# A change to a kernel

A Trainium2 kernel in Tile for eight cores. Each change is traced through the code before it is run; then its result is given, and at the end why.

## The inputs

From the reference program:

~~~python
D_MODEL = 1024
BATCH = 1
SEQ = 1024
DEPTH = 2
N_META = 16
BLOCK = 128
WINDOW = 128
A_HEADS = 8
A_KV_HEADS = 2
A_HEAD_DIM = 64
A_WIDTH = A_HEADS * A_HEAD_DIM
B_HEADS = 8
B_NOPE_DIM = 64
B_ROPE_DIM = 32
B_V_DIM = 64
B_WIDTH = B_HEADS * B_V_DIM
Q_LORA_RANK = 256
KV_LORA_RANK = 128
MIX_WIDTH = A_WIDTH + B_WIDTH
IN_SIZES = (A_WIDTH, A_KV_HEADS * A_HEAD_DIM, A_KV_HEADS * A_HEAD_DIM, A_WIDTH,
            Q_LORA_RANK, KV_LORA_RANK, B_ROPE_DIM, B_WIDTH)
IN_WIDTH = 2 * A_WIDTH + 2 * A_KV_HEADS * A_HEAD_DIM + Q_LORA_RANK + KV_LORA_RANK + B_ROPE_DIM + B_WIDTH
N_BUCKETS = 32
MAX_DISTANCE = 128
ROPE_THETA = 10000.0
EPS = 1e-6
kernel_name = "hymba_swa_mla_hybrid_encoder"
_drawn_inputs = setup_float32
def setup_float32(seed: int = 0) -> dict:
    key = jax.random.key(0)
    ks = jax.random.split(key, 16)
    f32 = jnp.float32
    nrm = lambda k, s, sc: jax.random.normal(k, s, f32) * sc
    gain = lambda k, s: 1.0 + 0.1 * jax.random.normal(k, s, f32)
    return {
        "x": nrm(ks[0], (BATCH, SEQ, D_MODEL), 1.0),
        "meta_tokens": nrm(ks[1], (N_META, D_MODEL), 1.0),
        "rel_bias_table": nrm(ks[2], (N_BUCKETS, A_HEADS), 0.5),
        "norm_in": gain(ks[3], (DEPTH, D_MODEL)),
        "w_in": nrm(ks[4], (DEPTH, D_MODEL, IN_WIDTH), D_MODEL ** -0.5),
        "sink_a": nrm(ks[5], (DEPTH, A_HEADS), 0.5),
        "norm_q_lat": gain(ks[6], (DEPTH, Q_LORA_RANK)),
        "w_uq": nrm(ks[7], (DEPTH, Q_LORA_RANK, B_HEADS * (B_NOPE_DIM + B_ROPE_DIM)), Q_LORA_RANK ** -0.5),
        "norm_kv_lat": gain(ks[8], (DEPTH, KV_LORA_RANK)),
        "w_ukv": nrm(ks[9], (DEPTH, KV_LORA_RANK, B_HEADS * (B_NOPE_DIM + B_V_DIM)), KV_LORA_RANK ** -0.5),
        "norm_out_a": gain(ks[10], (DEPTH, A_WIDTH)),
        "norm_out_b": gain(ks[11], (DEPTH, B_WIDTH)),
        "w_out": nrm(ks[12], (DEPTH, MIX_WIDTH, D_MODEL), MIX_WIDTH ** -0.5),
        "norm_final": gain(ks[13], (D_MODEL,)),
    }
def setup_float32(seed=0):
    import zlib
    import numpy as np
    out = dict(_drawn_inputs(seed))
    spreads = {}
    factors = {'sink_a': 8.0}
    for name, (base, spread) in spreads.items():
        noise = np.random.default_rng([zlib.crc32(name.encode()), seed]).standard_normal(out[name].shape)
        drawn = base * np.exp(spread * noise) if base else spread * noise
        out[name] = __import__('jax').numpy.asarray(drawn.astype(out[name].dtype))
    for name, factor in factors.items():
        out[name] = (out[name] * factor).astype(out[name].dtype)
    return out
def setup_inputs():
    return {k: jnp.asarray(v).astype(jnp.bfloat16) for k, v in setup_float32(0).items()}
~~~

## The kernel

This version passes the check below. Parts that the changes do not touch are left out, as marked.

~~~python
import numpy as np
import ml_dtypes
import concourse.bass as bass
from concourse import mybir
from concourse.replica_groups import dma_engine_bitmask_d2d, dma_engine_bitmask_pcie, get_cc_xor_peer_info
BF = mybir.dt.bfloat16
F32 = mybir.dt.float32
I32 = mybir.dt.int32
ET = mybir.EngineType
AF = mybir.ActivationFunctionType
OP = mybir.AluOpType
AX = mybir.AxisListType
# ... lines 13 to 18 left out
NVEC = SEG3 + 256
# ... lines 20 to 64 left out
def _to_rank0(arm, rank):
    to = get_cc_xor_peer_info(arm.logical - arm.logical % 8 + rank, rank, node_id_4=arm.node_id_4)
# ... lines 67 to 70 left out
class Op:
    def __init__(self, ways, deps, new, use, at, tail):
        self.ways, self.deps, self.new, self.use, self.at, self.tail = ways, list(deps), new, use, at, tail
        self.end = None
class Order:
# ... lines 76 to 79 left out
    def op(self, eng, dur, fn, deps=(), new=None, use=(), at=0, tail=0, alt=None):
        o = Op([(eng, dur, fn)] + ([alt] if alt else []), deps, new, use, at, tail)
        self.ops.append(o)
        for k in tuple(use) + ((new[0],) if new else ()):
            self.users.setdefault(k, []).append(o)
        return o
    def emit(self, o, way, end=0.0):
        if o.new:
            self.tiles[o.new[0]] = self.alloc(o.new[1])
            self.queue[o.new[1]].append(o.new[0])
        way[2]()
        o.eng, o.end = way[0], end
    def now(self, *ops):
        for o in ops:
            self.emit(o, o.ways[0])
    @staticmethod
    def lat(a, b):
        if b == "IF":
            return 700
        if a == "NET":
            return 550
        if b == "NET":
            return 350
        return 200 if a == "PE" and b != "PE" else 0 if a == b else 130
    def run(self):
        todo = [o for o in self.ops if o.end is None]
        prio = {}
        after = {}
        for o in self.ops:
            for d in o.deps:
# ... lines 110 to 116 stand in the diff
        free = {"PE": 0, "ACT": 0, "DVE": 0, "POOL": 0, "NET": 0, "SP": 0, "IF": 0}
        mm = 0
        while todo:
            best = []
            for o in todo:
                if any(d.end is None for d in o.deps):
                    continue
                prev = []
                if o.new:
                    q = self.queue[o.new[1]]
                    nb = self.BUFS[o.new[1]]
                    if len(q) >= nb:
                        prev = self.users[q[-nb]]
                        if any(u.end is None for u in prev):
                            continue
                for w in o.ways:
                    t = max([free[w[0]], o.at] + [d.end + self.lat(d.eng, w[0]) for d in list(o.deps) + prev])
                    best.append((t, t + w[1], o, w))
            if not best:
                num = {id(o): i for i, o in enumerate(self.ops)}
                print("STUCK", {t: [(k, [u.end for u in self.users[k]]) for k in q[-4:]] for t, q in self.queue.items()}, free)
                for o in todo[:400]:
                    nm = [k for k, v in self.users.items() if o in v]
                    print(num[id(o)], o.ways[0][0], nm, [ (num[id(d)], [k for k, v in self.users.items() if d in v], d.ways[0][0]) for d in o.deps if d.end is None])
            first = min(b[0] for b in best)
            t, end, o, w = max((b for b in best if b[0] <= first + 60), key=lambda b: (prio[b[2]], -b[1]))
# ... lines 143 to 147 left out
            if w[0] != "IF" and pe > free["PE"] + 350 and t >= free["PE"] + 300 and all(u.end is not None and u.end < free["PE"] for u in slots):
# ... lines 149 to 151 left out
                self.emit(d, d.ways[0], free["PE"] + 265)
# ... lines 153 to 161 left out
def kernel(tc, ins, outs):
# ... lines 163 to 165 left out
    with ExitStack() as ctx:
# ... lines 167 to 173 left out
        drp = ctx.enter_context(tc.tile_pool(name="drp", bufs=1, space=bass.MemoryType.DRAM))
# ... lines 175 to 229 left out
        def after(insts, other):
# ... lines 231 to 296 left out
        lim = cst.tile([1, 1], F32, name="lim")
        nc.gpsimd.memset(lim[:], 55.0 ** 2)
        nc.gpsimd.memset(VA[:, 0:8, 64:128], 1.0)
        nc.gpsimd.memset(VA[:, 8, :], 0.0)
        nc.gpsimd.memset(VA[0:16, 8, 64:128], 1.0)
        gall = cst.tile([128, 22], F32, name="gall")
        gam = cst.tile([128, 2, 8], BF, name="gam")
        def small_weights():
            g2 = PS("pa")
            nc.tensor.matmul(g2[:, 0:22], lhsT=gr2[:], rhs=ident[0:22, 0:22], start=True, stop=True)
            nc.scalar.copy(gall[:], g2[:, 0:22])
            for l in range(2):
                wuq[l] = cst.tile([128, 2, 128], BF, name=f"wuq{l}")
                wukv[l] = cst.tile([128, 128], BF, name=f"wukv{l}")
            scale_weights(0)
        def scale_weights(l):
            gq_ = gall[:, 0:4].rearrange("p (l k) -> p l k", l=2)
            nc.gpsimd.tensor_scalar_mul(wukv[l][:], wukv_raw[:, l], gall[:, 4 + l:5 + l])
            for k in range(2):
                nc.gpsimd.tensor_scalar_mul(wuq[l][:, k, 0:96], wuq_raw[:, l, k, :], gq_[:, l, k:k + 1])
            nc.gpsimd.tensor_copy(wuq[l][:, :, 96:112], wuq[l][:, :, 80:96])
            nc.gpsimd.tensor_copy(wuq[l][:, :, 112:128], wuq[l][:, :, 64:80])
            if l == 0:
                return
            for part in range(2):
                nc.gpsimd.tensor_copy(gam[:, :, part * 4:part * 4 + 4],
                                      gall[:, 6 + part * 8:14 + part * 8].rearrange("p (l k) -> p l k", l=2))
        bias = cst.tile([128, 8, 402], BF, name="bias")
        biasm = cst.tile([8, 2, 146], BF, name="biasm")
        def bias_tables(vec_d, vec):
            d = [nc.sync.dma_start(out=vec_d[:], in_=vec[:])]
            vt = vec_d[:, :].tensor
            def toep(off, np_, width):
                return bass.AP(vt, off, [[1, np_], [NVEC, 8], [1, width]])
            off_meta = (SEG2 - 143) - ((pid_s >= 1) + (pid_s >= 2)) * 128
            d.append(nc.sync.dma_start(out=bias[:, :, 16:400], in_=toep(SEG2, 128, 384)))
            d.append(nc.sync.dma_start(out=bias[:, :, 0:16], in_=toep(off_meta, 128, 16)))
            for hh in range(4):
                off = (SEG2 + 254 + hh * NVEC) - pid_s * 2
                d.append(nc.sync.dma_start(out=biasm[hh * 2:hh * 2 + 2, :, 0:144], in_=bass.AP(vt, off, [[1, 2], [4 * NVEC, 2], [1, 144]])))
            return d[1:]
        def rsq(out_ap, in_ap, scale, tmp, eps=EPS):
            nc.scalar.activation(tmp, in_ap, AF.Ln, bias=eps, scale=scale)
            nc.scalar.activation(out_ap, tmp, AF.Exp, scale=-0.5)
        grp = ((0, 3), (3, 6), (6, 8))
        def front(sch, l, u, sq, us, sqs, get, at=(0, 0, 0)):
# ... lines 343 to 349 left out
            def blocks(key, tag, js, lhs, rhs, deps):
                ops = []
                for g, (k0, k1) in enumerate(grp):
# ... lines 353 to 357 left out
                    ops.append(op("PE", 67 * len(js) * (k1 - k0), fn, deps=(deps[g] if isinstance(deps[g], list) else [deps[g]]) + ops[-1:], new=(key, tag) if g == 0 else None,
                                  use=() if g == 0 else (key,), at=at[g]))
# ... lines 360 to 362 left out
            pR = blocks(f"fR{l}", "pa", (0,), lambda k, j: wA[l][:, k, 320:448], u, [[get["swap"], pM[0]]] * 3)
# ... lines 364 to 367 left out
            e1 = op("DVE", 200, lambda: nc.vector.tensor_scalar(ee[:], psM()[:, 0:130], EPS / 1024, EPS * EPS, op0=OP.mult, op1=OP.add),
# ... lines 369 to 378 left out
            def root(v, key, n):
                a = op("DVE", 204, lambda: nc.vector.scalar_tensor_tensor(v[:], tile[key][:, 0:130], 1.0 / 256, ee[:], op0=OP.mult, op1=OP.add),
# ... lines 381 to 384 left out
            k1 = op("DVE", 204, lambda: nc.vector.tensor_tensor(csr[64:128], ropek[64:128], r[64:128], op=OP.mult), deps=[r2])
            k2 = op("DVE", 204, lambda: nc.vector.tensor_tensor(krt[64:128], tile[f"fR{l}"][64:128, 0:130], csr[64:128], op=OP.mult),
                    deps=[k1, pR], use=(f"fR{l}",))
            k3 = op("DVE", 204, lambda: nc.vector.tensor_tensor(kr[64:96], krt[64:96], krt[96:128], op=OP.add), deps=[k2])
            k4 = op("DVE", 204, lambda: nc.vector.tensor_tensor(kr[96:128], krt[64:96], krt[96:128], op=OP.add), deps=[k2])
            mK = op("DVE", 204, lambda: nc.vector.tensor_tensor(mine[:, 2], psC()[:, 260:390], vK[:], op=OP.mult), deps=[xK], use=(f"fC{l}",))
            def mq():
                st["sent"] = nc.vector.tensor_tensor(mine[:, 0:2], psC()[:, 0:260].rearrange("p (a t) -> p a t", t=130),
                                                     vQ[:].unsqueeze(1).broadcast_to([128, 2, 130]), op=OP.mult)
            mQ = op("DVE", 340, mq, deps=[xQ], use=(f"fC{l}",))
            def send(name, key, dst, src):
                def fn():
                    b = get["b"]
                    sem = dict(zip(("s1", "s2", "s3", "s4", "s5"), b["cc"].sems))[name]
                    st[name] = st.get(name, 0) + b["cc"].remote_dma_broadcast_einops(dst(b), src, remote_sem=sem, repeat="R p f -> S p R f")
                return fn
            bK = op("POOL", 60, send("s1", "GK", lambda b: b["GK"][:], mine[:, 2]), deps=[mK, get["open"]], tail=9000)
            bR = op("POOL", 60, send("s1", "KA", lambda b: b["KA"][64:128], kr[64:128, :]), deps=[bK, k3, k4], tail=9000)
            bQ = op("POOL", 60, send("s5", "GQ", lambda b: b["GQ"][:], mine[:, 0:2].rearrange("p a t -> p (a t)")), deps=[bR, mQ], tail=6000)
            pK = blocks(f"fK{l}", "ps", (0, 1), lambda k, j: wB[l][:, k, j * 128:(j + 1) * 128], u, [pC, pC, pC])
            m2 = op("DVE", 340, lambda: nc.vector.tensor_tensor(mine2[:], tile[f"fK{l}"][:, 0:260].rearrange("p (a t) -> p a t", t=130),
                                                                r[:].unsqueeze(1).broadcast_to([128, 2, 130]), op=OP.mult), deps=[pK, r2], use=(f"fK{l}",))
            bV = op("POOL", 60, send("s2", "KV", lambda b: KV[:, 1:9], mine2[:].rearrange("p a t -> p (a t)")), deps=[bQ, m2], tail=3000)
# ... lines 408 to 410 left out
        def layer(l, last, sch, st, get):
            T = 128 if last else 130
            op, tile = sch.op, sch.tiles
            b = get["b"]
# ... lines 415 to 425 left out
            for g0 in (0, 2):
                pj = []
                for j in range(2):
                    def qa(g0=g0, j=j):
                        for k in range(8):
                            nc.tensor.matmul(tile[f"qa{g0}"][:, j * T:(j + 1) * T],
                                             lhsT=wC[l][:, k, (g0 + j) * 128:(g0 + j + 1) * 128],
                                             rhs=u[:, k, 0:T], start=(k == 0), stop=(k == 7))
                    pj.append(op("PE", 536, qa, deps=pj[-1:] + (st["us"] if not last else []), new=(f"qa{g0}", "pa") if j == 0 else None,
                                 use=() if j == 0 else (f"qa{g0}",), at=0 if last else 7900))
                dv = []
                for par in range(2):
                    pr = slice(par * 64, par * 64 + 64)
                    dv.append(op("DVE", 340, lambda g0=g0, par=par, pr=pr: get.update(qa=nc.vector.tensor_tensor(
                        QA[g0 * 32:g0 * 32 + 64, g0 * 2:g0 * 2 + 4].rearrange("p (j e) t -> p j e t", e=2)[:, :, par, 0:T],
                        tile[f"qa{g0}"][pr, 0:2 * T].rearrange("p (a t) -> p a t", t=T),
                        r8[pr, 0:T].unsqueeze(1).broadcast_to([64, 2, T]), op=OP.mult)), deps=pj + ([] if last else [st["r8o"]]), use=(f"qa{g0}",)))
                qas[g0 // 2] = dv
            masks = []
            if not last:
                get["wload"] = [get["tbl"](qas[0][0:1])]
                for i, c0 in enumerate((16, 272)):
                    masks.append(op("DVE", 700, lambda i=i, c0=c0: nc.vector.tensor_scalar_add(
                        bias[:, :, c0:c0 + 128], bias[:, :, c0:c0 + 128], edge[:, i:i + 1]), deps=get["wload"], at=get["at_bias"]))
            YG = w1.tile([128, 8, T], BF, name="YG", tag="YG")
            ysq = w1.tile([128, 8, T], BF, name="ysq", tag="ysq")
            ry = w1.tile([128, 2, T], F32, name="ry", tag="ry")
            tmy = w1.tile([128, 2, T], F32, name="tmy", tag="tmy")
            z = w1.tile([128, 8, T], BF, name="z", tag="z")
            ez = w1.tile([128, 8, T], F32, name="ez", tag="ez")
            gate = w1.tile([128, 8, T], BF, name="gate", tag="gate")
            def gates(part, at):
                w0 = part * 4
                zs, mms = [], []
                for g0, n in ((w0, 3), (w0 + 3, 1)):
                    key = f"gate{g0}"
                    def mm(j, key=key, g0=g0):
                        c = (g0 + j) % 4 * 128
                        for k in range(8):
                            nc.tensor.matmul(tile[key][:, j * T:(j + 1) * T], lhsT=(wE if part else wD)[l][:, k, c:c + 128], rhs=u[:, k, 0:T],
                                             start=(k == 0), stop=(k == 7))
                    ms = []
                    for j in range(n):
                        ms.append(op("PE", 540, lambda j=j, mm=mm: mm(j), deps=ms[:1] + (st["us"] if not last else []) + get.get("wload", []), new=(key, "pa") if j == 0 else None,
                                     use=() if j == 0 else (key,), at=at))
                    mms += ms
                    zs.append(op("DVE", 160 + 105 * n, lambda key=key, g0=g0, n=n: nc.vector.tensor_tensor(
                        z[:, g0:g0 + n, :], tile[key][:, 0:n * T].rearrange("p (a t) -> p a t", t=T),
                        r[:, 0:T].unsqueeze(1).broadcast_to([128, n, T]), op=OP.mult), deps=ms, use=(key,)))
                c = slice(w0, w0 + 4)
                cl = op("DVE", 340, lambda: nc.vector.tensor_scalar_max(ez[:, c], z[:, c], -80.0), deps=zs)
                zg = op("POOL", 1010, lambda: nc.gpsimd.tensor_tensor(
                    z[:, c], z[:, c], gam[:, l, c].unsqueeze(2).broadcast_to([128, 4, T]), op=OP.mult), deps=[cl])
                e1 = op("ACT", 527, lambda: nc.scalar.activation(ez[:, c], ez[:, c], AF.Exp, scale=-1.0), deps=[cl])
                e2 = op("ACT", 527, lambda: nc.scalar.activation(ez[:, c], ez[:, c], AF.Ln, bias=1.0), deps=[e1])
                e3 = op("ACT", 527, lambda: nc.scalar.activation(gate[:, c], ez[:, c], AF.Exp, scale=-1.0), deps=[e2])
                gm_ = op("DVE", 340, lambda: nc.vector.tensor_tensor(gate[:, c], gate[:, c], z[:, c], op=OP.mult), deps=[e3, zg], tail=7000)
                return mms, zs, [cl, zg, e1, e2, e3, gm_]
            gm = w1.tile([128, 16], BF, name="gm", tag="gm")
            gmo = op("POOL", 137, lambda: nc.gpsimd.tensor_copy(gm[:].rearrange("p (a t) -> p a t", t=2), GK[:, :, 128:130]), deps=[netK])
            kas, qbs = [], []
            for i, (g0, g1) in enumerate(grp):
                n = g1 - g0
                def pk(i=i, g0=g0, g1=g1, n=n):
                    nc.tensor.matmul(tile[f"k{i}"][:, 0:n * 130], lhsT=wukv[l][:], rhs=GK[:, g0:g1, :], start=True, stop=True)
                def pq(i=i, g0=g0, g1=g1, n=n):
                    for k in range(2):
                        nc.tensor.matmul(tile[f"q{i}"][:, 0:n * 130], lhsT=wuq[l][:, k, :], rhs=GQ[:, g0:g1, k * 130:(k + 1) * 130],
                                         start=(k == 0), stop=(k == 1))
                k_ = op("PE", 67 * n, pk, deps=[netK] + get.get("wts", []), new=(f"k{i}", "ps"))
                d, a = ((lambda cp: lambda i=i, g0=g0, g1=g1, n=n: cp(
                    KA[0:64, g0:g1, :], tile[f"k{i}"][0:64, 0:n * 130].rearrange("p (a t) -> p a t", t=130)))(cp_)
                    for cp_ in (nc.vector.tensor_copy, nc.scalar.copy))
                kas.append(op("ACT", 54 + 107 * n, a, deps=[k_], use=(f"k{i}",), alt=("DVE", 60 + 136 * n, d)))
                q_ = op("PE", 134 * n, pq, deps=[netQ] + get.get("wts", []), new=(f"q{i}", "ps"))
                q1 = op("DVE", 68 + 136 * n, lambda i=i, g0=g0, g1=g1, n=n: nc.vector.tensor_tensor(
                    QB[64:128, g0:g1, :], tile[f"q{i}"][64:128, 0:n * 130].rearrange("p (a t) -> p a t", t=130), ropeq[64:128, g0:g1, :],
                    op=OP.mult), deps=[q_], use=(f"q{i}",))
# ... lines 504 to 506 left out
                qbs.append(q2)
# ... lines 508 to 510 left out
            v0 = op("PE", 272, vv, deps=[netK] + get.get("wts", []), new=("vv", "pa"))
# ... lines 512 to 517 left out
            kmo = op("POOL", 137, lambda: nc.gpsimd.tensor_copy(KMt[:, 0:16].rearrange("p (a t) -> p a t", t=2), KA[:, :, 128:130]), deps=kas)
            qmo = None
            if not last:
                qmo = op("POOL", 137, lambda: nc.gpsimd.tensor_copy(qm[:].rearrange("p (a t) -> p a t", t=2), QB[:, :, 128:130]), deps=qbs)
# ... lines 522 to 527 left out
            sk = op("DVE", 610, lambda: nc.vector.tensor_tensor(sqb[0:96, 0], kf, kf, op=OP.mult), deps=kas)
            sq_ = op("DVE", 620, lambda: nc.vector.tensor_tensor(sqb[:, 1], qf, qf, op=OP.mult), deps=qbs)
# ... lines 530 to 538 left out
            n2 = op("DVE", 85, lambda: nc.vector.tensor_reduce(mx[:], tile["nrm"][0:104, 0:20].rearrange("p (a t) -> p a t", a=2), axis=AX.X, op=OP.max),
                    deps=[n1], use=("nrm",))
            n3 = op("PE", 110, turn, deps=[n2], new=("mxt", "pa"))
            n4 = op("DVE", 281, lambda: nc.vector.tensor_reduce(big[:], tile["mxt"][0:1, 0:208].rearrange("p (a t) -> p a t", a=2), axis=AX.X, op=OP.max),
                    deps=[n3], use=("mxt",))
            fl = op("DVE", 130, lambda: nc.vector.scalar_tensor_tensor(flag[:], big[:, 0:1], big[:, 1:2], lim[:], op0=OP.mult, op1=OP.is_gt), deps=[n4])
# ... lines 545 to 552 left out
            kbo = op("POOL", 580, lambda: band(kband, 0), deps=[netV])
            sno = op("POOL", 130, lambda: nc.gpsimd.tensor_copy(bias[:, :, 400:401], snk_b[:, l, :].unsqueeze(2)), at=get["at_bias"])
            vbo = op("POOL", 580, lambda: band(vband, 130), deps=[netV])
            mops = {}
            if not last:
                mops["q"] = op("POOL", 137, lambda: nc.gpsimd.tensor_copy(QM[:].rearrange("p k (a t) -> p (k a) t", t=2), QA[:, :, 128:130]),
                               deps=qas[0] + qas[1])
                mops["k"] = op("POOL", 367, lambda: band0(km, 0), deps=[netV])
                mops["v"] = op("POOL", 367, lambda: band0(vm, 130), deps=[netV])
                mops["s"] = op("POOL", 125, lambda: nc.gpsimd.tensor_copy(biasm[:, :, 144:145], snkm_b[:, l, :].unsqueeze(2)), at=get["at_bias"])
# ... lines 563 to 565 left out
            def unsafe_path():
                unsafe = nc.values_load(flag[0:1, 0:1], engines=(ET.PE, ET.Activation, ET.DVE))
                with tc.If(unsafe != 0):
# ... lines 569 to 579 left out
                    for t in range(8 if last else 9):
# ... lines 581 to 590 left out
                        nc.tensor.matmul(ps[:, 0:nq], lhsT=nm[0:nq].broadcast_to([nq, 128]), rhs=ident[0:nq, 0:nq], start=True, stop=True)
                        nc.scalar.copy(row, ps[96:97, 0:nq])
                    for c in range(2):
# ... lines 594 to 607 left out
                        nc.vector.tensor_tensor(YN[:, 2 * c:2 * c + 2, :], p3[:, :, 0:64], rc[:].unsqueeze(2).broadcast_to([128, 2, 64]), op=OP.mult)
            Fs, Ss, br = [], {}, []
            def latent():
                Vs, Es = {}, {}
                kg = (0, 0, 0, 1, 1, 1, 2, 2)
                for c in range(4):
                    for p in range(5):
# ... lines 615 to 624 left out
                                PTs[c] = wk.tile([128, 9, 256], BF, name="PT", tag="PT")
                            nc.scalar.activation(PTs[c][:, js[0]:js[0] + n, :], tile[key][:, 0:n * 256].rearrange("p (a t) -> p a t", t=256),
                                                 AF.Exp)
                        def v_(c=c, js=js):
                            for j in js:
                                for i in range(2):
                                    nc.tensor.matmul(tile[f"v{c}"][:, i * 65:i * 65 + 65], lhsT=PTs[c][:, j, i * 128:(i + 1) * 128],
                                                     rhs=VA[:, j, 0:65], start=(j == 0 and i == 0), stop=(j == 8), skip_group_check=True)
                        so = op("PE", 131 * n, s_, new=(key, "ps"),
                                deps=([Es[c, p - 1].deps[0]] if p else [Es[c - 1, 4].deps[0]] if c else [])
                                + [qbs[kg[2 * c]], qbs[kg[2 * c + 1]]] + ([kmo] if p == 4 else [kas[kg[js[-1]]]]) + [netK] + br)
                        Ss[c, p] = so
                        Es[c, p] = op("ACT", 50 + 214 * n, e_, deps=[so] + ([Es[c, p - 1]] if p else [Es[c - 1, 4]] if c else [])
                                      + ([Vs[c - 2, 4]] if c > 1 and p == 0 else []), use=(key,))
                        Vs[c, p] = op("PE", 66 * n, v_, deps=[Es[c, p], vam if p == 4 else vao] + ([Vs[c, p - 1]] if p else []),
                                      new=(f"v{c}", "pv") if p == 0 else None, use=(f"v{c}",) if p else ())
                    def f_(c=c):
                        p3 = tile[f"v{c}"][:, 0:130].rearrange("p (a t) -> p a t", t=65)
                        rc = wk.tile([128, 2], F32, name="rc", tag="rc")
# ... lines 644 to 650 stand in the diff
                PTq = w1.tile([128, 9, 16], BF, name="PTq", tag="PTq")
                rq = sm.tile([64, 16], F32, name="rq", tag="rq")
                def m1():
                    for j in range(9):
                        kk = KA[:, j, 0:128] if j < 8 else KMt[:, :]
                        nc.tensor.matmul(tile["bm"][:, j * 16:(j + 1) * 16], lhsT=kk, rhs=qm[:], start=True, stop=True)
                def m2():
                    for j in range(9):
                        nc.tensor.matmul(tile["bo"][:, 0:16], lhsT=VA[:, j, :], rhs=PTq[:, j, :], start=(j == 0), stop=(j == 8))
                o1 = op("PE", 230, m1, new=("bm", "pa"), deps=br + [qmo, kmo])
                o2 = op("ACT", 171, lambda: nc.scalar.activation(PTq[:], tile["bm"][:, 0:144].rearrange("p (a t) -> p a t", t=16), AF.Exp),
                        deps=[o1], use=("bm",))
                o3 = op("PE", 230, m2, deps=[o2, vao, vam], new=("bo", "pa"))
                o4 = op("ACT", 64, lambda: nc.scalar.activation(rq[:], tile["bo"][64:128, 0:16], AF.Ln), deps=[o3], use=("bo",))
                o5 = op("ACT", 107, lambda: nc.scalar.activation(rq[:], rq[:], AF.Exp, scale=-1.0), deps=[o4])
                return op("DVE", 85, lambda: nc.vector.tensor_tensor(YTm[:], tile["bo"][0:64, 0:16].rearrange("p (a t) -> p a t", t=2),
                                                              rq[:].rearrange("p (a t) -> p a t", t=2), op=OP.mult), deps=[o5], use=("bo",), tail=9000)
            YA = w1.tile([128, 4, 130], BF, name="YA", tag="YA")
            P = w1.tile([128, 8, 402], BF, name="P", tag="P")
# ... lines 670 to 674 left out
            def window():
# ... lines 676 to 682 left out
                vd = op("POOL", 550, lambda: nc.gpsimd.tensor_copy(V2[:, :, :, 1, :], V2[:, :, :, 0, :]), deps=[vc])
                ys = []
                for kv in range(2):
                    es, cps = [], []
                    hs = slice(kv * 4, kv * 4 + 4)
                    for h in range(kv * 4, kv * 4 + 4):
# ... lines 689 to 693 left out
                        lo = op("PE", 412, lg, new=(key, "pa"), deps=[kbo, sno] + masks + qas[h // 4], at=get["at_bias"])
                        mo = op("DVE", 482, lambda h=h, key=key: nc.vector.tensor_reduce(
                            nmx[:, h:h + 1], tile[key][:, 0:401], axis=AX.X, op=OP.max, negate=True), deps=[lo], use=(key,))
                        es.append(op("ACT", 571, lambda h=h, key=key: nc.scalar.activation(
# ... lines 698 to 702 left out
                    dgo = op("POOL", 995, lambda hs=hs, dg=dg: nc.gpsimd.tensor_tensor(
                        dg[:], ident.unsqueeze(1).broadcast_to([128, 4, 128]), rden[:, hs].unsqueeze(2).broadcast_to([128, 4, 128]),
                        op=OP.mult), deps=[rd])
                    for hh in range(4):
                        h, key = kv * 4 + hh, f"t{kv * 4 + hh}"
                        def tr(h=h, hh=hh, key=key, dg=dg):
                            for i in range(4):
                                nc.tensor.matmul(tile[key][0:100, i * 128:(i + 1) * 128], lhsT=P[:, h, i * 100:(i + 1) * 100], rhs=dg[:, hh, :],
                                                 start=True, stop=True)
                        to = op("PE", 264, tr, deps=[dgo], new=(key, "pa"))
                        d, a = both(lambda cp, hh=hh, key=key, PTA=PTA: lambda: cp(
                            PTA[:, :, hh, :], tile[key][0:100, :].rearrange("p (a t) -> p a t", t=128)))
                        cps.append(op("DVE", 598, d, deps=[to], use=(key,), alt=("ACT", 478, a)))
                    def pv(kv=kv, PTA=PTA):
                        for i in range(4):
                            nc.tensor.matmul(tile[f"p{kv}"][:, :], lhsT=V2[:, i, kv].rearrange("p a b -> p (a b)"),
                                             rhs=PTA[:, i].rearrange("p a t -> p (a t)"), start=(i == 0), stop=(i == 3))
                    po = op("PE", 1052, pv, deps=cps + [vd], new=(f"p{kv}", "pa"))
                    for par in range(2):
                        pr = slice(par * 64, par * 64 + 64)
# ... lines 723 to 729 stand in the diff
                nmm = sm.tile([8, 2], F32, name="nmm", tag="nmm")
                dm = sm.tile([8, 2], F32, name="dm", tag="dm")
                Pm = wk.tile([8, 2, 146], BF, name="Pm", tag="Pm")
                dgm = wk.tile([8, 2, 8], BF, name="dgm", tag="dgm")
                PTm = wk.tile([72, 2, 2, 8], BF, name="PTm", tag="PTm")
                def vals():
                    for i in range(2):
                        nc.tensor.matmul(tile["mv"][0:72, i * 128:(i + 1) * 128], lhsT=vm[:, i * 72:(i + 1) * 72], rhs=ident, start=True, stop=True)
                def lg():
                    for kv in range(2):
                        o = slice(kv * 146, kv * 146 + 145)
                        nc.tensor.matmul(tile["ml"][0:8, o], lhsT=QM[:, kv, :], rhs=km[:, 0:145], start=True, stop=False)
                        nc.tensor.matmul(tile["ml"][0:8, o], lhsT=swap2[0:8, :], rhs=biasm[:, kv, 0:145], start=False, stop=True)
                def ex():
                    for kv in range(2):
                        nc.scalar.activation(Pm[:, kv, 0:145], tile["ml"][0:8, kv * 146:kv * 146 + 145], AF.Exp, bias=nmm[:, kv:kv + 1],
                                             accum_out=dm[:, kv:kv + 1])
                def dg_():
                    nc.vector.reciprocal(dm[:], dm[:])
                    for kv in range(2):
                        nc.vector.tensor_scalar_mul(dgm[:, kv, :], ident[0:8, 0:8], dm[:, kv:kv + 1])
                def tr():
                    for kv in range(2):
                        for i in range(2):
                            o = (kv * 2 + i) * 8
                            nc.tensor.matmul(tile["mt"][0:72, o:o + 8], lhsT=Pm[:, kv, i * 72:(i + 1) * 72], rhs=dgm[:, kv, :], start=True, stop=True)
                def pv():
                    for kv in range(2):
                        for i in range(2):
                            nc.tensor.matmul(tile["mp"][:, kv * 8:kv * 8 + 8], lhsT=VM[:, i, kv].rearrange("p a b -> p (a b)"), rhs=PTm[:, kv, i, :],
                                             start=(i == 0), stop=(i == 1))
                def ya():
                    for kv in range(2):
                        for par in range(2):
                            pr = slice(par * 64, par * 64 + 64)
                            nc.vector.tensor_copy(YA[pr, kv * 2:kv * 2 + 2, 128:130],
                                                  tile["mp"][pr, kv * 8:kv * 8 + 8].rearrange("p (a e t) -> p a e t", e=2, t=2)[:, :, par, :])
                v1 = op("PE", 132, vals, new=("mv", "pa"), deps=[mops["v"]])
                v2 = op("ACT", 264, lambda: nc.scalar.copy(VM[:, :, :, 0, :], tile["mv"][0:72, 0:256].rearrange("p (a b c) -> p a b c", a=2, b=2)),
                        deps=[v1], use=("mv",))
                v3 = op("POOL", 336, lambda: nc.gpsimd.tensor_copy(VM[:, :, :, 1, :], VM[:, :, :, 0, :]), deps=[v2])
                l1 = op("PE", 600, lg, new=("ml", "pa"), deps=[mops["q"], mops["k"], mops["s"]], at=get["at_bias"])
                l2 = op("DVE", 367, lambda: nc.vector.tensor_reduce(
                    nmm[:], tile["ml"][0:8, 0:292].rearrange("p (a t) -> p a t", t=146)[:, :, 0:145], axis=AX.X, op=OP.max, negate=True),
                    deps=[l1], use=("ml",))
                l3 = op("ACT", 716, ex, deps=[l2], use=("ml",))
                l4 = op("DVE", 420, dg_, deps=[l3])
                l5 = op("PE", 100, tr, deps=[l4], new=("mt", "pa"))
# ... lines 778 to 784 stand in the diff
                    for i in range(4):
                        nc.tensor.matmul(tile["an"][:, 0:T], lhsT=ones[:], rhs=ysq[:, i, :], start=(i == 0), stop=(i == 3))
                o1 = op("DVE", 340, lambda: nc.vector.tensor_tensor(ysq[:, 0:4, :], Y, Y, op=OP.mult), deps=ys)
                o2 = op("DVE", 340, lambda: nc.vector.tensor_tensor(YG[:, 0:4, :], Y, gate[:, 0:4], op=OP.mult), deps=ys + [gated])
                o3 = op("PE", 268, nm, deps=[o1], new=("an", "pa"))
                o4 = op("ACT", 160, lambda: nc.scalar.activation(tmy[:, 0, :], tile["an"][:, 0:T], AF.Ln, bias=EPS, scale=1.0 / 512),
                        deps=[o3], use=("an",))
                o5 = op("ACT", 202, lambda: nc.scalar.activation(ry[:, 0, :], tmy[:, 0, :], AF.Exp, scale=-0.5), deps=[o4])
                return op("DVE", 610, lambda: nc.vector.tensor_tensor(YG[:, 0:4, :], YG[:, 0:4, :], ry[:, 0:1, :].broadcast_to([128, 4, T]), op=OP.mult),
                   deps=[o2, o5])
            mm0, z0, rest0 = gates(0, get["at_gates"][0])
            mm1, z1, rest1 = gates(1, get["at_gates"][1])
            latent()
            ytm = None if last else b_meta()
            ys = window()
            if not last:
                ys += a_meta()
            an = a_norm(ys, rest0[5])
            inc = {}
# ... lines 804 to 812 left out
            x4 = [] if last else [op("POOL", 60, e4, deps=[ytm])]
            x3 = op("POOL", 60, e3, deps=Fs + x4 + br)
# ... lines 815 to 819 left out
            def eps_():
                h_ = nc.vector.tensor_scalar(ssq[:, 1:2], ssq[:, 1:2], 1.0 / 512, EPS, op0=OP.mult, op1=OP.add)
                if not last:
                    after(dmas["D", 1], h_)
# ... lines 824 to 829 left out
            c2 = op("DVE", 335, lambda: nc.vector.scalar_tensor_tensor(junk2[:], half, 1.0, half, op0=OP.mult, op1=OP.mult, accum_out=ssq[:, 1:2]),
                    deps=[net])
            c3 = op("DVE", 69, eps_, deps=[c2] + get.get("lds", []))
            get["c3"] = c3
            c4 = op("ACT", 188, lambda: nc.scalar.activation(ssq[:, 0:1], ssq[:, 0:1], AF.Ln, bias=ssq[:, 1:2], scale=1.0 / 512), deps=[c1, c3])
            c5 = op("ACT", 94, lambda: nc.scalar.activation(ssq[:, 0:1], ssq[:, 0:1], AF.Exp, scale=-0.5), deps=[c4])
            c6 = op("DVE", 163, lambda: nc.vector.tensor_scalar_mul(dgb[:], ident, ssq[:, 0:1]), deps=[c5])
            c7 = op("PE", 264, bt, deps=[c6], new=("bt", "pa"))
            c8 = op("DVE", 602, lambda: nc.vector.tensor_tensor(YG[:, 4:8, 0:128], tile["bt"][:, :].rearrange("p (a t) -> p a t", t=128),
                                                                gate[:, 4:8, 0:128], op=OP.mult), deps=[c7, rest1[5]], use=("bt",))
            yb, ybx = [c8], []
            if not last:
# ... lines 842 to 849 left out
                d0 = op("POOL", 260, mx_, deps=[net])
                d1 = op("DVE", 73, lambda: nc.vector.tensor_tensor(msq, YBx[:], YBx[:], op=OP.mult), deps=[d0])
                d2 = op("DVE", 73, lambda: nc.vector.tensor_tensor(YG[:, 4:8, 128:130], YBx[:], gate[:, 4:8, 128:130], op=OP.mult), deps=[d0, rest1[5]])
# ... lines 853 to 856 left out
                d6 = op("DVE", 77, lambda: nc.vector.tensor_tensor(YG[:, 4:8, 128:130], YG[:, 4:8, 128:130],
                                                                   ry[:, 1:2, 128:130].broadcast_to([128, 4, 2]), op=OP.mult), deps=[d2, d5])
# ... lines 859 to 864 left out
        sq0 = w1.tile([128, 8, 130], BF, name="sq", tag="sq")
        us, sqs = [], []
        for gi, (g0, g1) in enumerate(grp):
            n = g1 - g0
            def turn(gi=gi, g0=g0, g1=g1):
                for k in range(g0, g1):
                    o = (k - g0) * 130
                    nc.tensor.matmul(tile[f"x{gi}"][:, o:o + 128], lhsT=x_sb[:, k * 128:(k + 1) * 128], rhs=ident, start=True, stop=True)
                for k in range(g0, g1):
                    o = (k - g0) * 130
                    nc.tensor.matmul(tile[f"x{gi}"][:, o + 128:o + 130], lhsT=m_sb[0:2, k * 128:(k + 1) * 128], rhs=ident[0:2, 0:2],
                                     start=True, stop=True)
            t_ = op("PE", 160 * n, turn, new=(f"x{gi}", "ps"))
            h_ = op("ACT", 54 + 107 * n, lambda gi=gi, g0=g0, g1=g1, n=n: nc.scalar.copy(
                h0[:, g0:g1, :], tile[f"x{gi}"][:, 0:n * 130].rearrange("p (a t) -> p a t", t=130)), deps=[t_], use=(f"x{gi}",))
            us.append(op("DVE", 68 + 136 * n, lambda g0=g0, g1=g1, n=n: nc.vector.tensor_tensor(
                u0[:, g0:g1, :], h0[:, g0:g1, :], gin[:, 0, g0:g1].unsqueeze(2).broadcast_to([128, n, 130]), op=OP.mult), deps=[h_]))
            sqs.append(op("ACT", 20 + 130 * n, lambda g0=g0, g1=g1: nc.scalar.activation(sq0[:, g0:g1, :], h0[:, g0:g1, :], AF.Square), deps=[h_]))
        get0 = dict(b=bufs0, swap=op("DVE", 204, lambda: swap_a(0), at=2730), open=op("POOL", 0, lambda: None), at_bias=16400, at_gates=(19500, 22700))
        st0 = front(sch, 0, u0, sq0, us, sqs, get0, at=(1500, 2730, 2730))
        smw = op("POOL", 2900, small_weights, at=5400)
        bvc = {}
        def bias_mm(i):
            c0, c1 = 512 * i, min(NVEC, 512 * i + 512)
            nc.tensor.matmul(tile[f"bv{i}"][0:8, 0:c1 - c0], lhsT=tab[:], rhs=oneh[:, c0:c1], start=True, stop=True)
        vec = w1.tile([8, NVEC], BF, name="vec", tag="P")
        bvs = []
        for i in range(3):
            c0, c1 = 512 * i, min(NVEC, 512 * i + 512)
            m_ = op("PE", 70 + (c1 - c0) // 3, lambda i=i: bias_mm(i), new=(f"bv{i}", "pa"), at=4000)
            bvs.append(op("ACT", 478, lambda i=i, c0=c0, c1=c1: nc.scalar.copy(vec[:, c0:c1], tile[f"bv{i}"][0:8, 0:c1 - c0]), deps=[m_], use=(f"bv{i}",),
                          alt=("DVE", 598, lambda i=i, c0=c0, c1=c1: nc.vector.tensor_copy(vec[:, c0:c1], tile[f"bv{i}"][0:8, 0:c1 - c0]))))
        def tables():
            after(bias_tables(drp.tile([8, NVEC], BF, name="vec_d"), vec), get0["qa"])
            load_x(0, wD, "D", 768, 1280, "wD")
            load_x(0, wE, "E", 1696, 2208, "wE")
            load_o(0)
        get0["wts"] = [smw]
        get0["tbl"] = lambda qa: op("SP", 0, tables, deps=bvs + [st0["bQ"]] + qa)
        L0 = layer(0, False, sch, st0, get0)
        def loads():
            load_a(1)
            load_x(1, wB, "B", 512, 768, "wB")
            load_x(1, wC, "C", 0, 512, "wC")
            load_x(1, wD, "D", 768, 1280, "wD")
            load_x(1, wE, "E", 1696, 2208, "wE")
        lds = op("SP", 0, loads, deps=[L0["x3"]])
        get0["c3"].deps.append(lds)
        sc1 = op("POOL", 2900, lambda: scale_weights(1), at=26000)
        YG0 = L0["YG"]
        u1 = wk.tile([128, 8, 130], BF, name="u", tag="u")
        sq1 = w1.tile([128, 8, 130], BF, name="sq", tag="sq")
        hb = cst.tile([128, 8, 128], BF, name="hb")
        us, sqs, hbs = [], [], []
        for bb, (g0, g1) in enumerate(grp):
            n = g1 - g0
            key = f"o{bb}"
            def res(key=key, g0=g0, g1=g1):
                for mt in range(g0, g1):
                    o = (mt - g0) * 130
                    cs = slice(mt * 128, (mt + 1) * 128)
                    nc.tensor.matmul(tile[key][:, o:o + 128], lhsT=x_sb[:, cs], rhs=ident, start=(mt == g0), stop=False, skip_group_check=True)
                    nc.tensor.matmul(tile[key][:, o + 128:o + 130], lhsT=m_sb[0:2, cs], rhs=ident[0:2, 0:2], start=False, stop=False,
                                     skip_group_check=True)
            def proj(e0, key=key, g0=g0, g1=g1):
                for mt in range(g0, g1):
                    o = (mt - g0) * 130
                    for e in range(e0, e0 + 4):
                        nc.tensor.matmul(tile[key][:, o:o + 130], lhsT=wO[0][:, e, mt * 128:(mt + 1) * 128], rhs=YG0[:, e, :], start=False,
                                         stop=(e == 7), skip_group_check=True)
            p3 = lambda key=key, n=n: tile[key][:, 0:n * 130].rearrange("p (a t) -> p a t", t=130)
# ... lines 936 to 938 left out
            us.append(op("DVE", 68 + 136 * n, lambda p3=p3, g0=g0, g1=g1, n=n: nc.vector.tensor_tensor(
                u1[:, g0:g1, :], p3(), gin[:, 1, g0:g1].unsqueeze(2).broadcast_to([128, n, 130]), op=OP.mult), deps=[o3], use=(key,)))
            sqs.append(op("ACT", 54 + 107 * n, lambda p3=p3, g0=g0, g1=g1: nc.scalar.activation(sq1[:, g0:g1, :], p3(), AF.Square),
                          deps=[o3, us[-1]], use=(key,)))
            hbs.append(op("DVE", 60 + 136 * n, lambda p3=p3, g0=g0, g1=g1: nc.vector.tensor_copy(hb[:, g0:g1, :], p3()[:, :, 0:128]),
                          deps=[sqs[-1]], use=(key,)))
        get1 = dict(at_bias=0, at_gates=(0, 0))
        get1["open"] = op("POOL", 60, lambda: get1.update(b=open_layer()), deps=L0["free"])
        get1["swap"] = op("POOL", 460, lambda: swap_a(1), deps=[lds])
# ... lines 948 to 950 left out
        after(dmas["O", 1], st1["sent"])
# ... lines 952 to 961 left out
        for hf in range(2):
# ... lines 963 to 972 left out
            sqs.append(op("ACT", 571, lambda hf=hf: nc.scalar.activation(junk[:], tile[f"f{hf}"][:, :], AF.Square, accum_out=sq2[:, hf:hf + 1]),
# ... lines 974 to 981 left out
        nc.vector.scalar_tensor_tensor(of[:, 0:512], pf[0][:, :], rf[:, 0:1], gfin[:, 0:512], op0=OP.mult, op1=OP.mult)
        nc.vector.tensor_tensor(of[:, 512:1024], of[:, 512:1024], gfin[:, 512:1024], op=OP.mult)
        FO = wop.tile([128, 8, 1024], BF, name="FO", tag="wO")
        with tc.collective(replica_groups=ALL, shared_outs=[FO[:]], sems=7) as cc:
            for arm in tc.SwitchCoreId([ET.Pool], n=256):
                rank = arm.logical % 8
                if rank == 0:
# ... lines 989 to 991 left out
                else:
                    cc.remote_dma(FO[:, rank, :], of[:], remote_sem=cc.sems[rank - 1], **_to_rank0(arm, rank))
# ... lines 994 to 997 left out
~~~

## The check

Each version is built for the chip and then run in the instruction-level simulator with its race detector on. The run must end, and the outputs must be finite and agree with the reference within bounds. A version can fail by a data race, a semaphore race, a deadlock, NaN or inf, wrong values, a read of memory that it has not written, or a refusal by the build. The simulator fills memory that was never written with NaN and refuses most reads of bytes that still belong to an earlier tile. Tile gives a tile its slot at its first write; tiles of one tag take their slots in the order in which the code first writes them, while other ready work may be reordered; a deadlock over slots is found when the kernel is built.

## Change 1, to the kernel above

~~~diff
--- before.py
+++ after.py
@@ -110,7 +110,7 @@
                 after.setdefault(d, []).append(o)
         def rank(o):
             if o not in prio:
-                prio[o] = o.ways[0][1] + max([o.tail] + [rank(n) + self.lat(o.ways[0][0], n.ways[0][0]) for n in after.get(o, ())])
+                prio[o] = o.ways[0][1] + o.tail + max([0] + [rank(n) + self.lat(o.ways[0][0], n.ways[0][0]) for n in after.get(o, ())])
             return prio[o]
         for o in todo:
             rank(o)
@@ -644,7 +644,7 @@
                         nc.vector.reciprocal(rc[:], p3[:, :, 64])
                         nc.vector.tensor_tensor(YN[:, 2 * c:2 * c + 2, :], p3[:, :, 0:64],
                                                           rc[:].unsqueeze(2).broadcast_to([128, 2, 64]), op=OP.mult)
-                    Fs.append(op("DVE", 410, f_, deps=[Vs[c, 4]], use=(f"v{c}",), tail=2500))
+                    Fs.append(op("DVE", 410, f_, deps=[Vs[c, 4]], use=(f"v{c}",)))
                     if c == 1:
                         br.append(op("IF", 0, unsafe_path, deps=[fl] + Fs + ([qmo] if qmo else [])))
             def b_meta():
@@ -723,7 +723,7 @@
                         d, a = both(lambda cp, kv=kv, par=par, pr=pr: lambda: cp(
                             YA[pr, kv * 2:kv * 2 + 2, 0:128],
                             tile[f"p{kv}"][:, :].rearrange("p (i e t) -> p i e t", i=2, e=2)[pr, :, par, :]))
-                        ys.append(op("DVE", 331, d, deps=[po], use=(f"p{kv}",)))
+                        ys.append(op("DVE", 331, d, deps=[po], use=(f"p{kv}",), tail=2500))
                 return ys
             def a_meta():
                 VM = w1.tile([72, 2, 2, 2, 64], BF, name="VM", tag="VM")
@@ -778,7 +778,7 @@
                 l6 = op("DVE", 98, lambda: nc.vector.tensor_copy(PTm[:], tile["mt"][0:72, 0:32].rearrange("p (a b c) -> p a b c", a=2, b=2)),
                         deps=[l5], use=("mt",))
                 l7 = op("PE", 100, pv, deps=[l6, v3], new=("mp", "pa"))
-                return [op("DVE", 276, ya, deps=[l7], use=("mp",))]
+                return [op("DVE", 276, ya, deps=[l7], use=("mp",), tail=2500)]
             def a_norm(ys, gated):
                 Y = YA[:, :, 0:T]
                 def nm():
~~~

### Trace

1. Hunks in order.
 - (a) `rank`: `max([o.tail] + ...)` becomes `o.tail + max([0] + ...)`. It alters only the number in `prio`.
 - (b) The `f_` op of `latent` loses `tail=2500`. It reads PSUM tile `v{c}` (tag "pv") and writes `rc` and `YN`.
 - (c) The `YA` copies of `window` gain `tail=2500`. They read `p{kv}` (tag "pa") and write `YA[..., 0:128]`.
 - (d) The `ya` op of `a_meta` gains `tail=2500`. It reads `mp` and writes `YA[..., 128:130]`.
 No tile, shape, bank, semaphore or operand is edited.

2. Hunk (a): does the recursion still end, and is every op ranked? `if o not in prio` memoises, and `after` follows the unchanged `deps` edges. For an op without successors the value is `dur + tail + 0`, the old value. For an op with successors and tail 0 the formula is the same as before. Durations and tails are nonnegative, and `lat` returns 0 to 700, so every list has a valid maximum. Closed by `max([0] + ...)`.

3. Which numbers move? `bK` has tail 9000 and successor `bR` with tail 9000, then `bQ` with 6000, then `bV` with 3000. The old maximum took the longest of tail and chain; now the tails add, giving `bK` 27000 over the bare chain durations when that chain wins. The gate multiply (`gm_`, tail 7000) also adds its tail to its successors, and so do hunks (c) and (d). Ancestors such as `mK`, `pC`, `lo` and `po` rise.

4. Where does `prio` act? In `max((b for b in best if b[0] <= first + 60), key=...)`. It chooses only among ops whose start lies within 60 of the earliest. Candidates were filtered by `if any(d.end is None for d in o.deps): continue`, so no declared producer can come after its consumer. The suspicion left is an undeclared producer.

5. Undeclared producer 1: `l1` reads `biasm[:, kv, 0:145]`. Columns 0:144 come from the DMA in `bias_tables`, column 144 from `mops["s"]`. The deps of `l1` are q, k and s, not `wload`. Could `lg` be emitted before `tables`? `tables` needs `bvs`, `bQ` and `qas[0][0]`. `l1` needs all of `qas` through `mops["q"]`, needs netV through `mops["k"]`, and has `at=16400`. `bvs` have `at=4000` and no other input. `tables` has engine SP and duration 0, so its start is its producers' ends plus latency. With these times it comes out far before 16400, and the choice cannot skip an earlier op by more than 60. The order rests on estimated time, but the margin is thousands.

6. Undeclared producer 2: `sno` and the masks write `bias`. `lo` lists `[kbo, sno] + masks + qas[h // 4]`, and masks depend on `wload`; this closes by deps. `mops["s"]` writes column 144, disjoint from the DMA's `0:144`. `sno` writes 400:401, disjoint from 16:400 and 0:16.

7. Tag "P": `vec` shares it with `P`. `vec` is written by `bvs`; the first `P` write follows `lo`, which follows the masks, `tables` and `bvs`. No priority can turn this round.

8. Slot cycle over PSUM: an op with `new` is held until every user of `q[-nb]` has an `end`. So a new "ps", "pa" or "pv" tile is not written ahead of the old tile's readers in program order. `small_weights` calls `PS("pa")` outside this queue; its matmul and `scalar.copy` are emitted together, and it needs a free slot at about 5400. Could raised ranks of the front leave every "pa" slot with pending readers there? The slot count and the front's allocations are left out; the front's ops were already long-ranked, so a reversal is not shown.

9. Hunk (b): does a lower `f_` delay the `IF`? `br` depends on `Fs`, and S ops built after c == 1 carry `br`. A later `f_` only makes them wait. "pv" tile `v{c}` is protected by `use=(f"v{c}",)`. The `PT` slot is guarded by `Vs[c - 2, 4]` in the deps of `Es[c, 0]`, so its old reader is emitted first.

10. Hunks (c) and (d): `op(..., use=..., tail=2500)` matches the signature. The two writes cover distinct columns, and `a_norm` takes `deps=ys`, including the `a_meta` op. The reads of `YA` therefore follow on any ranking.

11. Remote sends: can raised tails swap them? `bR` depends on `bK`, `bQ` on `bR`, and `bV` on `bQ`; `x3` depends on `x4`. Within each of these two chains the order is fixed by deps, the same on all cores, so semaphore counts do not change. Data order between engines comes from Tile's tracking of the emitted program.

12. Weighing: the change retunes the list scheduler. The riskiest access is the `biasm` read in `lg`, ordered by `at=get["at_bias"]` and the duration-0 `tables` op. Next is the untracked "pa" tile in `small_weights`, which could deadlock. Neither is shown to fail. The forecast is a pass.

Verdict before the run: it passes the check (chance of passing: 85 in 100).

### Result

The version read memory that it had not written, or went out of bounds.

~~~text
concourse.bass_interp.WorkerFailure: Worker process crashed during simulation: 1 (exit code 1), 2 (exit code 1), 3 (exit code 1), 4 (exit code 1), 5 (exit code 1), 6 (exit code 1), 7 (exit code 1), 8 (exit code 1)
Worker 1 raised RuntimeError: Attempt to read data for sbuf tensor gam_214 (id: 41) accessed memory that's uninitialized
(The other workers' errors are in this exception's `raised`, and on stderr.)
~~~

## Trying a fix

Worker 1 reports a read of `gam_214` (id 41) before anything wrote it. No trace step names `gam`. Its printed writers are the two copies in `scale_weights`, but `if l == 0: return` leaves before them, so they run only in `sc1`, whose time is `at=26000`. Layer 0's `zg` reads `gam[:, l, c]` with `deps=[cl]` only, while its gate matmuls may start at 19500 and 22700. Order therefore rested on estimated times. Hunk (a) adds `gm_`'s tail of 7000 to its successors' chain instead of taking the maximum, raising the gate ops' ranks; likely `zg` thus got ahead of `sc1`. The repair must fill `gam` early and declare it. `gall` is complete in `small_weights`; waiting for `sc1` would hold layer 0's `zg` past 26000. `l1` has the same slip towards the `biasm` DMAs, as step 5 noted.

~~~diff
--- before.py
+++ after.py
@@ -317,5 +317,5 @@
             nc.gpsimd.tensor_copy(wuq[l][:, :, 96:112], wuq[l][:, :, 80:96])
             nc.gpsimd.tensor_copy(wuq[l][:, :, 112:128], wuq[l][:, :, 64:80])
-            if l == 0:
+            if l == 1:
                 return
             for part in range(2):
@@ -476,5 +476,5 @@
                 cl = op("DVE", 340, lambda: nc.vector.tensor_scalar_max(ez[:, c], z[:, c], -80.0), deps=zs)
                 zg = op("POOL", 1010, lambda: nc.gpsimd.tensor_tensor(
-                    z[:, c], z[:, c], gam[:, l, c].unsqueeze(2).broadcast_to([128, 4, T]), op=OP.mult), deps=[cl])
+                    z[:, c], z[:, c], gam[:, l, c].unsqueeze(2).broadcast_to([128, 4, T]), op=OP.mult), deps=[cl] + get.get("wts", []))
                 e1 = op("ACT", 527, lambda: nc.scalar.activation(ez[:, c], ez[:, c], AF.Exp, scale=-1.0), deps=[cl])
                 e2 = op("ACT", 527, lambda: nc.scalar.activation(ez[:, c], ez[:, c], AF.Ln, bias=1.0), deps=[e1])
@@ -769,5 +769,5 @@
                         deps=[v1], use=("mv",))
                 v3 = op("POOL", 336, lambda: nc.gpsimd.tensor_copy(VM[:, :, :, 1, :], VM[:, :, :, 0, :]), deps=[v2])
-                l1 = op("PE", 600, lg, new=("ml", "pa"), deps=[mops["q"], mops["k"], mops["s"]], at=get["at_bias"])
+                l1 = op("PE", 600, lg, new=("ml", "pa"), deps=[mops["q"], mops["k"], mops["s"]] + get["wload"], at=get["at_bias"])
                 l2 = op("DVE", 367, lambda: nc.vector.tensor_reduce(
                     nmm[:], tile["ml"][0:8, 0:292].rearrange("p (a t) -> p a t", t=146)[:, :, 0:145], axis=AX.X, op=OP.max, negate=True),
~~~

`small_weights` now fills both layers' halves of `gam` right after `gall`, and layer 0's `zg` lists `smw` through `get["wts"]`, so no ranking can put the read first. `l1` now follows `tables`. Neither edge closes a cycle: `smw` has no deps, and `tables` needs only `bvs`, `bQ` and `qas`. No tile is added. The remaining risk is another undeclared order, in left-out lines, which this read hid. The failing version already got through the build, so a pass is likely. Chance of passing: 84 in 100.

The patched version passed the check.

The run bears out that writing `gam` in `small_weights` and declaring it for `zg` removes the reported read; nothing was run on a chip. It cures the fault and keeps the change whole. The `l1` edge ran in the same patch, so neither it nor the `gam` edits were tested alone. "must fill `gam` early" is too strong: an edge from `sc1` to `zg` would order them too, later. The durations 2900 of `smw` and `sc1` should follow the moved copies.

## Why change 1 failed

The deciding rule is from the code: an op is emitted by its `deps`, tile slots, estimated time and priority, never by its operands, and Tile orders what is emitted. Before, only estimated times and priorities, likely delaying the gates past `sc1`, protected these lines. Part 0's `zg` could start at 22595 and part 1's at 25795, both before 26000. A chip would be harmed: `z` is multiplied by bytes nothing wrote.

The trace in hindsight. Step 4 found the right question: "The suspicion left is an undeclared producer." Steps 5 to 7 then tested only `biasm`, `bias` and the tag "P". `gam` was not visited, although step 3 had noted that "The gate multiply (`gm_`, tail 7000) also adds its tail". The sum was available before the run: gates from 19500, four matmul groups of 540 to 21660, 200 latency, 265 for `zs`, 340 for `cl` and 130 latency give 22595, which is 3405 before `sc1` may start.

Step 12 is false in ranking the `biasm` read riskiest: its margin was in the safe direction, while that of `gam` was reversed. The "pa" tile in `small_weights` that it names next was left as unproven; the patched version still has that call, and passed. Step 5 is inexact in giving `bvs` an `at=4000` and no other input: that time stands on their matmuls `m_`, on which `bvs` depend; its conclusion is not touched. The sum 27000 in step 3 is right.

To carry over. When a change alters the priorities of a list scheduler, take each op's operands to their writers and check for a declared dependency; where only an `at` time separates them, compute the reader's earliest start against the writer's.
